# A change to a kernel

A Trainium2 kernel in Tile for eight cores. Each change is traced through the code before it is run; then its result is given, and at the end why.

## The inputs

From the reference program:

~~~python
D_MODEL = 1024
BATCH = 1
SEQ = 1024
DEPTH = 2
EPS = 1e-6
N_EVEN = (DEPTH + 1) // 2
N_ODD = DEPTH // 2
CONV_WIDTH = D_MODEL // 2
CONV_KERNEL = 31
MLSTM_HEADS = 4
MLSTM_HEAD_DIM = (D_MODEL // 2) // MLSTM_HEADS
MLSTM_WIDTH = MLSTM_HEADS * MLSTM_HEAD_DIM
MLSTM_QK_CONV = 4
MLSTM_CHUNK = 64
EVEN_IN = 2 * CONV_WIDTH + 4 * MLSTM_WIDTH + 2 * MLSTM_HEADS
GLA_HEADS = 4
GLA_KEY_DIM = (D_MODEL // 2) // GLA_HEADS
GLA_VAL_DIM = D_MODEL // GLA_HEADS
GLA_KW = GLA_HEADS * GLA_KEY_DIM
GLA_VW = GLA_HEADS * GLA_VAL_DIM
GLA_GATE_RANK = 16
GLA_TAU = 16.0
GLA_CHUNK = 64
ODD_IN = 2 * GLA_KW + 2 * GLA_VW + GLA_GATE_RANK
FFN_HIDDEN = -(-8 * D_MODEL // (3 * 256)) * 256
kernel_name = "hybrid_conv_mlstm_gla_trunk"
~~~

The reference program's inputs, by name, type and shape, before any split over the cores:

~~~text
x: bfloat16 [1, 1024, 1024]
mix_norm_g: bfloat16 [2, 1024]
ffn_norm_g: bfloat16 [2, 1024]
ffn_w1: bfloat16 [2, 1024, 2816]
ffn_w3: bfloat16 [2, 1024, 2816]
ffn_w2: bfloat16 [2, 2816, 1024]
ev_w_in: bfloat16 [1, 1024, 3080]
ev_conv_w: bfloat16 [1, 31, 512]
ev_conv_b: bfloat16 [1, 512]
ev_ln_g: bfloat16 [1, 512]
ev_ln_b: bfloat16 [1, 512]
ev_qk_conv_w: bfloat16 [1, 4, 1024]
ev_qk_conv_b: bfloat16 [1, 1024]
ev_gate_b: bfloat16 [1, 8]
ev_head_g: bfloat16 [1, 512]
ev_w_out: bfloat16 [1, 1024, 1024]
od_w_in: bfloat16 [1, 1024, 3088]
od_gate_w2: bfloat16 [1, 16, 512]
od_gate_b: bfloat16 [1, 512]
od_head_g: bfloat16 [1, 1024]
od_w_out: bfloat16 [1, 1024, 1024]
final_norm_g: bfloat16 [1024]
~~~

## The kernel

This version passes the check below. Parts that the changes do not touch are left out, as marked.

~~~python
import math
import concourse.bass as bass
from concourse import mybir
from concourse import masks
from concourse.libnrt import PhysicalAddress, logical_to_physical_core_id
from concourse.kernels.custom_comms.subchip_allgather import get_dma_mask_from_physical
F32 = mybir.dt.float32
BF = mybir.dt.bfloat16
U8 = mybir.dt.uint8
ACT = mybir.ActivationFunctionType
OP = mybir.AluOpType
AX = mybir.AxisListType
ET = mybir.EngineType
P = 128
T = 1024
D = 1024
HID = 2816
NH = HID // 128
# ... lines 19 to 34 left out
def body(tc, ins, outs):
    nc = tc.nc
    cm = [
        tc.sbuf_pool(name="const", bufs=1),
        tc.sbuf_pool(name="keep", bufs=1),
# ... lines 40 to 44 left out
    const, keep, ffw, xp, work, psp = [c.__enter__() for c in cm]
# ... lines 46 to 54 left out
    class Exchanges:
# ... lines 56 to 79 left out
        def p2p(self, sends, sources, acquire):
            recv = self.sem()
            want = set()
            for arm in tc.SwitchCoreId([ET.Pool]):
# ... lines 84 to 88 left out
                want.add(sum(bin(get_dma_mask_from_physical(phys(arm, q), phys(arm, rank))).count("1") for q in sources(rank)))
            (count,) = want
            return lambda: self.cc.wait_inc(recv, count, acquire=acquire)
        def close(self):
            self.cm.__exit__(None, None, None)
# ... lines 94 to 96 left out
    def load(out, in_):
        d = nc.sync.dma_start(out=out, in_=in_)
        if gate[0] is not None:
# ... lines 100 to 102 left out
    xt = act.tile([P, 8, D], BF, name="xt", tag="xt")
# ... lines 104 to 143 left out
    xo = keep.tile([P, D], BF, name="xo")
    load(xo[:], x[bass.ds(pid * P, P), :])
    def bcast(ap1d, n, name):
        t = keep.tile([P, n], BF, name=name)
# ... lines 148 to 154 left out
    wo1 = [keep.tile([P, 4, D], BF, name="wo1%d" % i, tag=("wo", "wob")[i]) for i in range(2)]
# ... lines 156 to 158 left out
    class Pieces:
# ... lines 160 to 183 left out
        def load_x(self, count):
            if self.t4 is None:
# ... lines 186 to 204 left out
    nc.gpsimd.tensor_tensor(out=id2[:], in0=ident[:, 0:64], in1=ident[:, 64:128], op=OP.add)
# ... lines 206 to 217 left out
    def split(hi, lo, src):
        nc.vector.tensor_copy(hi, src)
        nc.vector.tensor_tensor(out=lo, in0=src, in1=hi, op=OP.subtract)
# ... lines 221 to 242 left out
    def pair_tiles(name):
        fTo = keep.tile([P, 8, 128], BF, name="fTo" + name, tag="fTo")
        XS = keep.tile([P, 2, 512], F32, name="XS" + name, tag="XS")
        RS = keep.tile([P, 3], F32, name="RS" + name, tag="RS")
# ... lines 247 to 249 left out
    def front(i):
# ... lines 251 to 254 left out
        junk = work.tile([P, D], BF, name="junk", tag="junk", bufs=1)
        nc.scalar.activation(out=junk[:], in_=xt[:, i, :], func=ACT.Square, scale=float(D ** -0.5), accum_out=st8[:, i : i + 1])
    def rs_half(hf):
        s = slice(4 * hf, 4 * hf + 4)
        nc.gpsimd.tensor_scalar(out=rs8[:, s], in0=st8[:, s], scalar1=EPS, scalar2=None, op0=OP.add)
        pow_rs(rs8[:, s])
        split(rsh[:, s], rsl[:, s], rs8[:, s])
    def rsr_half(hf):
        s = slice(4 * hf, 4 * hf + 4)
# ... lines 264 to 268 left out
    def fold(eng, a, b):
        if eng is nc.vector:
# ... lines 271 to 281 left out
    def vog_out(i2, pv):
        s = slice(2 * i2, 2 * i2 + 2)
# ... lines 284 to 300 left out
    def conv_th(cz):
        th = act.tile([64, 512], BF, name="th", tag="th", bufs=2)
        nc.scalar.activation(out=th[:], in_=cz[64:128, :], func=ACT.Tanh, scale=0.5)
        return cz, th
    def conv_u(hf, cz, th):
        for ph in range(2):
            nc.vector.scalar_tensor_tensor(
# ... lines 308 to 311 left out
                op0=OP.add,
# ... lines 313 to 326 left out
    def qk_bias(pq):
        xb_ = act.tile([P, 512], F32, name="xq", tag="cz", bufs=2)
        nc.vector.tensor_scalar(out=xb_[:], in0=pq[:], scalar1=prm[:, 41:42], scalar2=None, op0=OP.add)
        th = act.tile([P, 512], BF, name="tq", tag="tq", bufs=2)
        nc.scalar.activation(out=th[:], in_=xb_[:], func=ACT.Tanh, scale=0.5)
        return xb_, th
    def qk_silu(hf, xb_, th):
        return nc.vector.scalar_tensor_tensor(out=qo[:, 512 * hf : 512 * hf + 512], in0=th[:], scalar=1.0, in1=xb_[:], op0=OP.add, op1=OP.mult)
    def warm(n, rhs=None):
        rhs = zeros[:] if rhs is None else rhs
# ... lines 337 to 378 left out
    nc.vector.tensor_tensor(out=gt[:], in0=gt[:], in1=gb[:].unsqueeze(1).to_broadcast([P, 8, 2]), op=OP.add)
# ... lines 380 to 386 left out
    nc.scalar.activation(out=gl_[:], in_=gabs[:], func=ACT.Exp, scale=-1.0)
    nc.scalar.activation(out=gl_[:], in_=gl_[:], func=ACT.Ln, bias=1.0)
    nc.scalar.activation(out=tog, in_=tog, func=ACT.Tanh, scale=0.5)
# ... lines 390 to 393 left out
    nc.vector.tensor_tensor_scan(out=incl[:], data0=ones[:, 0:8], data1=logf[:], initial=0.0, op0=OP.mult, op1=OP.add)
# ... lines 395 to 402 left out
    split(ach[:], acl[:], acol[:])
# ... lines 404 to 439 left out
    for hf in range(2):
        t = slice(4 * hf, 4 * hf + 4)
        nc.gpsimd.tensor_tensor(out=md[hf][:], in0=Mbv[:, t, :], in1=big[:].unsqueeze(1).to_broadcast([P, 4, P]), op=OP.add)
        nc.gpsimd.tensor_tensor(out=md[hf][:], in0=md[hf][:], in1=acol[:, t].unsqueeze(2).to_broadcast([P, 4, P]), op=OP.subtract)
    def dw_off(j, hf):
        c0, c1 = max(128 * j + 128, 512 * hf), 512 * hf + 512
        nc.scalar.activation(out=DW[:, 1024 * j + c0 : 1024 * j + c1], in_=Mb[:, c0:c1], func=ACT.Exp, scale=-1.0, bias=acol[:, j : j + 1])
    def dw_diag(hf):
        t = slice(4 * hf, 4 * hf + 4)
        nc.scalar.activation(out=DW[:].rearrange("p (j c) -> p j c", c=1152)[:, t, 0:P], in_=md[hf][:], func=ACT.Exp, scale=-1.0)
# ... lines 450 to 467 left out
    def max_sum(hf, mj):
        w = 64
        while w > 1:
            nc.gpsimd.tensor_tensor(out=mj[:, :, 0:w], in0=mj[:, :, 0:w], in1=mj[:, :, w : 2 * w], op=OP.add)
            w //= 2
        nc.gpsimd.tensor_tensor(out=em[:, 4 * hf : 4 * hf + 4].unsqueeze(2), in0=mj[:, :, 0:1], in1=mj[:, :, 1:2], op=OP.add)
# ... lines 474 to 480 left out
    nc.gpsimd.tensor_tensor(out=em[:], in0=bcum[:], in1=em[:], op=OP.add)
# ... lines 482 to 491 left out
    def conv_dw(hf, ms=range(16), pcv=None):
        pcv = pcv or ps([P, 256])
        for m in ms:
            nc.tensor.matmul(pcv[:], lhsT=wd[:, m, :, :].rearrange("p a b -> p (a b)"), rhs=ust[:, 256 * hf + m : 256 * hf + m + 256], start=(m == 0), stop=(m == 15))
        return pcv
    def conv_bias(hf, pcv):
        o = slice(256 * hf, 256 * hf + 256)
        for ph in range(2):
            c = slice(64 * ph, 64 * ph + 64)
            if hf == 0:
                nc.scalar.activation(out=cc2[:, o, ph], in_=pcv[c, :], func=ACT.Identity, bias=prm[c, 32:33])
            else:
                nc.vector.tensor_scalar(out=cc2[:, o, ph], in0=pcv[c, :], scalar1=prm[c, 32:33], scalar2=None, op0=OP.add)
# ... lines 505 to 516 left out
    SC = 0.25 * float(128 ** -0.5)
    def score(j, c0, c1, on_act):
        score_out(score_mm(j, c0, c1), on_act)
# ... lines 520 to 523 left out
    def score_out(sc, on_act):
        pS, j, c0, c1 = sc
        w = c1 - c0
        o = slice(poff[j] + c0 - 128 * j, poff[j] + c1 - 128 * j)
        d = slice(1024 * j + c0, 1024 * j + c1)
        if on_act:
            a = 4608 + 512 * (nscr[0] % 6)
            nscr[0] += 1
            nc.scalar.activation(out=PTS[:, a : a + w], in_=pS[:, 0:w], func=ACT.Copy, scale=SC)
# ... lines 533 to 537 left out
    sqh = work.tile([P, 8, 64], BF, name="sqh", tag="junk", bufs=1)
# ... lines 539 to 548 left out
    def av_out(hf):
        p = po[hf]
        s = slice(4 * hf, 4 * hf + 4)
# ... lines 552 to 559 left out
        nc.vector.scalar_tensor_tensor(out=hn[:, s, :], in0=tog[:, s, :], scalar=1.0, in1=hm[:], op0=OP.add, op1=OP.mult)
        na = 4 if hf == 0 else 2
        for ii in range(na):
            i = 4 * hf + ii
            nc.scalar.activation(out=sqh[:, i, :], in_=hn[:, i, :], func=ACT.Square, accum_out=ss1[:, i : i + 1])
# ... lines 565 to 567 left out
        for ii in range(na, 4):
            i = 4 * hf + ii
            nc.vector.scalar_tensor_tensor(out=sqh[:, i, :], in0=hn[:, i, :], scalar=1.0, in1=hn[:, i, :], op0=OP.mult, op1=OP.mult, accum_out=ss1[:, i : i + 1])
        yield
        split(payh[:, s, 64], payh[:, s, 65], ss1[:, s])
        yield
    catT = keep.tile([P, 8, 128], BF, name="catT1", tag="catT")
# ... lines 575 to 591 left out
    nc.scalar.activation(out=em[:], in_=em[:], func=ACT.Exp, scale=-1.0)
# ... lines 593 to 603 left out
    nc.scalar.activation(out=PTS[:, 7680:8192], in_=rccf, func=ACT.Identity, scale=1.0 / 512, accum_out=cst[:, 0:1])
    nc.gpsimd.tensor_scalar(out=cst[:, 1:2], in0=cst[:, 0:1], scalar1=-float(512 ** -0.5), scalar2=None, op0=OP.mult)
    nc.scalar.activation(out=PTS[:, 7680:8192], in_=rccf, func=ACT.Square, scale=float(512 ** -0.5), bias=cst[:, 1:2], accum_out=cst[:, 2:3])
# ... lines 607 to 610 left out
    nc.gpsimd.tensor_scalar(out=cst[:, 3:4], in0=cst[:, 2:3], scalar1=EPS, scalar2=None, op0=OP.add)
# ... lines 612 to 627 left out
    for r in range(4):
        nc.scalar.activation(out=catT[:, r, :], in_=pun[:, r, :], func=ACT.Silu, scale=prm[:, 43 + r : 44 + r], bias=prm[:, 47 + r : 48 + r])
    OPC = [(0, 512), (512, 768), (768, 1024)]
    def op_mm(py, catT, wo, rs, pieces=range(3)):
# ... lines 632 to 635 left out
    def resid(py, res, rs, n, xn, xb, st2):
        c = slice(512 * n, 512 * n + 512)
        for o in (xb, xn):
            if o is None:
                continue
            if rs is None:
                nc.vector.tensor_tensor(out=o[:, c], in0=py[:], in1=res[:, c], op=OP.add)
            else:
                nc.vector.scalar_tensor_tensor(out=o[:, c], in0=py[:], scalar=rs, in1=res[:, c], op0=OP.mult, op1=OP.add)
        junk = work.tile([P, D], BF, name="junk", tag="junk", bufs=1)
        nc.scalar.activation(out=junk[:, 0:512], in_=xn[:, c], func=ACT.Square, scale=float(D ** -0.5), accum_out=st2[:, n : n + 1])
    def rs_of(sa, sb):
        rs = keep.tile([P, 1], F32, name="rs1", tag="rs1", bufs=2)
        nc.vector.tensor_scalar(out=rs[:], in0=sa, scalar1=sb, scalar2=EPS, op0=OP.add, op1=OP.add)
        pow_rs(rs[:])
        return rs
    def outproj(py, mm, res, l, name):
        xn = keep.tile([P, D], F32, name="xr" + name, tag="xa")
        xb = work.tile([P, D], BF, name="xb", tag="xb")
        st2 = work.tile([P, 2], F32, name="st2", tag="st2")
        fT = keep.tile([P, 8, 128], BF, name="fT" + name, tag="fT")
        def add(j):
            a, b = OPC[j]
            nc.vector.tensor_tensor(out=xb[:, a:b], in0=py[j][:], in1=res[:, a:b], op=OP.add)
# ... lines 660 to 665 left out
        def evac(j, pt, k):
# ... lines 667 to 670 left out
            else:
                nc.scalar.activation(out=fT[:, k, :], in_=o, func=ACT.Copy, scale=g)
        mm(0)
        add(0)
        mm(1)
        add(1)
# ... lines 677 to 683 left out
        add(2)
# ... lines 685 to 692 left out
        for (a, b), p in zip(OPC, py):
            nc.vector.tensor_tensor(out=xn[:, a:b], in0=p[:], in1=res[:, a:b], op=OP.add)
# ... lines 695 to 697 left out
            junk = work.tile([P, D], BF, name="junk", tag="junk", bufs=1)
            nc.scalar.activation(out=junk[:, 0:512], in_=xn[:, a : a + 512], func=ACT.Square, scale=float(D ** -0.5), accum_out=st2[:, a // 512 : a // 512 + 1])
        return xn, fT, st2
# ... lines 701 to 704 left out
    nc.vector.tensor_reduce(out=s4[:], in_=ssv, axis=AX.XY, op=OP.add)
    nc.vector.tensor_scalar(out=s4[:], in0=s4[:], scalar1=1.0 / 128, scalar2=EPS, op0=OP.mult, op1=OP.add)
# ... lines 707 to 719 left out
    def ffn(pcs, fT, st_in, xin, pair, open_group, after, cuts, name, hook):
        exA, fTo, XS, RS = pair
        gT = keep.tile([P, 2, NC, 128], BF, name="gT" + name, tag="gT")
        wait_f = exA.p2p(lambda rank: [(rank ^ 1, fTo[:], fT[:])], lambda rank: [rank ^ 1], [fTo[:]])
        pabs = {}
        def mm(j, own):
            if own:
                pabs[j] = ps([P, 2, 2, 128])
            for wi_ in range(2):
                w = pcs.tiles[2 * (j // 2) + wi_]
                c = slice(128 * (j % 2), 128 * (j % 2) + 128)
# ... lines 731 to 745 left out
        split(hl[:, 0, 0:1], hl[:, 1, 0:1], rs[:])
# ... lines 747 to 749 left out
        exA.close()
        split(hl[:, 0, 1:2], hl[:, 1, 1:2], RS[:, 2:3])
        rr = keep.tile([P, 2, 128], F32, name="rr", tag="rr")
# ... lines 753 to 761 left out
        ex, GT = open_group()
        hook(0)
        def post(i):
            j0, j1 = GP[i]
            acq = [GT[t][:, NC * h + j0 : NC * h + j1, :] for t in range(2) for h in range(2)]
            def sends(rank):
                m = rank % 2
                o = slice(NC * m + j0, NC * m + j1)
                return [(r, GT[t][:, o, :], gT[:, t ^ m, j0:j1, :]) for r in (rank ^ 1, rank) for t in range(2)]
            return ex.p2p(sends, lambda rank: [rank, rank, rank ^ 1, rank ^ 1], acq)
# ... lines 772 to 803 left out
        xn = keep.tile([P, 2, 512], F32, name="xf" + name, tag="xb")
        xn_all.append(xn)
        pend = []
        pys = {}
        def run(t, a, b, pieces):
# ... lines 809 to 819 left out
            if 2 in pieces:
                pend.append((t, a, b, py, XS[:, t, a:b], RS[:, t : t + 1], xn[:, t, a:b], ex))
        for t in range(2):
            mine = [c for c in cuts if c[0] == t]
            for phase in ([(0, 1), (2,)] if t == 0 else [(0, 1, 2)]):
                for c in mine:
                    run(*c, phase)
        after(*pend.pop())
        return xn
# ... lines 829 to 842 left out
    def halves(t, B):
        return t.rearrange("p (b two c) -> p b two c", two=2, c=B)
    def consts2():
        gp.tensor_copy(Wk[:, 0, :], tri[:])
        gp.tensor_tensor(out=Wk[:, 1, :], in0=ones[:], in1=tri[:], op=OP.subtract)
        for n_, B in ((2, 64), (3, 32)):
            blockdiag(B)
            gp.tensor_copy(halves(Wk[:, n_, :], B)[:, :, 0, :], halves(lb[:], B)[:, :, 0, :])
            gp.tensor_copy(halves(Wk[:, n_, :], B)[:, :, 1, :], halves(tb[:], B)[:, :, 1, :])
        gp.tensor_copy(bm[:], tb[:])
        blockdiag(16)
        gp.tensor_scalar(out=halves(Wb[:], 16)[:, :, 0, :], in0=halves(lb[:], 16)[:, :, 0, :], scalar1=-1.0, scalar2=None, op0=OP.mult)
        gp.tensor_copy(halves(Wb[:], 16)[:, :, 1, :], halves(tb[:], 16)[:, :, 1, :])
# ... lines 856 to 859 left out
    fb = tc.sbuf_pool(name="ffb", bufs=1, reuse_waits="tile")
    ffb = fb.__enter__()
    def load_b(pcs, n):
        while len(pcs.tiles) < len(pcs.src) and n:
            pcs.load(ffb, 1, "b%d" % len(pcs.tiles))
            n -= 1
    def tiles_GT(name):
        return [ffb.tile([P, NH, 128], BF, name="GT%s%d" % (name, t)) for t in range(2)]
    w2v_ = ins["od_w_in"][0].rearrange("(k p) n -> p k n", p=P)
    w2 = keep.tile([P, 8, 384], BF, name="w2")
    wgl = keep.tile([P, 4, 16], BF, name="wgl")
# ... lines 871 to 895 left out
    wo2 = [keep.tile([P, 4, D], BF, name="wo2%d" % i, tag=("wo", "wob")[i]) for i in range(2)]
    wov = ins["od_w_out"][0].rearrange("(r p) n -> p r n", p=P)
    nT = [keep.tile([P, 512], BF, name="nT%d" % n) for n in range(2)]
    nR = keep.tile([P, 2, 18], BF, name="nR")
    hR = hp.tile([P, 8, 2, 18], BF, name="hR")
    xres = keep.tile([P, 2, 512], F32, name="xres")
# ... lines 902 to 907 left out
    st2f = keep.tile([P, 3], F32, name="st2f")
# ... lines 909 to 912 left out
    def gather(t, a, b, py, xin, rs, xn, ex):
# ... lines 914 to 916 left out
        nc.vector.scalar_tensor_tensor(out=xb[:, a:b], in0=py[:], scalar=rs, in1=xin, op0=OP.mult, op1=OP.add)
# ... lines 918 to 923 left out
        gate[0] = ex.send(h2[t][:, :, a:b], nT[t][:, a:b], **AG)
        nc.vector.scalar_tensor_tensor(out=xn, in0=py[:], scalar=rs, in1=xin, op0=OP.mult, op1=OP.add)
        junk = work.tile([P, D], BF, name="junk", tag="junk", bufs=1)
        c = CUT0.index((t, a, b))
        nc.scalar.activation(out=junk[:, 0 : b - a], in_=xn, func=ACT.Square, scale=float(D ** -0.5), accum_out=st2f[:, c : c + 1])
        if b == 512 and t == 1:
# ... lines 930 to 935 left out
            nc.vector.tensor_tensor(out=st2f[:, 1:2], in0=st2f[:, 1:2], in1=st2f[:, 2:3], op=OP.add)
# ... lines 937 to 939 left out
            gate[0] = ex.send(hR[:].rearrange("p r t c -> p r (t c)"), nR[:].rearrange("p t c -> p (t c)"), **AG)
            xa = xn_all[0]
            ex.p2p(lambda rank: [(rank - rank % 2 + q, xres[:, rank % 2, :], xa[:, q, :]) for q in range(2)], lambda rank: [rank, rank ^ 1], [xres[:]])()
            ex.close()
    def open0():
        GT = tiles_GT("0")
# ... lines 946 to 991 left out
    def z_out(pv, r):
        t = slice(r, r + 3, 2)
# ... lines 994 to 1000 left out
    def logits(hf):
# ... lines 1002 to 1007 left out
        nc.scalar.activation(out=ab[:], in_=ab[:], func=ACT.Exp, scale=-1.0)
# ... lines 1009 to 1013 left out
    def gate_exp(hf):
        t = slice(4 * hf, 4 * hf + 4)
        ers[hf] = act.tile([P, 4, 128], F32, name="er", tag="f32", bufs=3)
        nc.scalar.activation(out=ers[hf][:], in_=zt[:, t, 128:256], func=ACT.Exp, scale=-1.0)
    def gate_sig(hf):
        er = ers[hf]
        nc.scalar.activation(out=er[:], in_=er[:], func=ACT.Ln, bias=1.0)
        nc.scalar.activation(out=er[:], in_=er[:], func=ACT.Exp, scale=-1.0)
    def gate_mul(hf):
        t = slice(4 * hf, 4 * hf + 4)
# ... lines 1024 to 1038 left out
    def kinds(hf):
        for i in range(4 * hf, 4 * hf + 4):
            pe = ps([P, 4, 128])
            nc.tensor.matmul(pe[:], lhsT=la[:, i, :], rhs=Wk[:], start=True, stop=True)
            nc.scalar.activation(out=EX[:, i, :, :], in_=pe[:], func=ACT.Exp, scale=IT)
# ... lines 1044 to 1051 left out
    def base(hf, clb):
        s = slice(4 * hf, 4 * hf + 4)
        for e, sc in ((eb[1], -IT), (eb[0], IT)):
            nc.scalar.activation(out=e[:, s, :], in_=clb[:], func=ACT.Exp, scale=sc)
    def mul(out, a, b, eng=nc.vector):
        eng.tensor_tensor(out=out, in0=a, in1=b, op=OP.mult)
    def mul_kb(hf):
        t = slice(4 * hf, 4 * hf + 4)
        mul(kb[:, t, :], k3[:, t, :], EX[:, t, 1, :])
    def mul_qb(hf):
        t = slice(4 * hf, 4 * hf + 4)
        mul(qb[:, t, :], q3[:, t, :], EX[:, t, 0, :], nc.gpsimd)
    def mul_k(hf):
        t = slice(4 * hf, 4 * hf + 4)
# ... lines 1066 to 1069 left out
    def mul_q(hf, eng):
        t = slice(4 * hf, 4 * hf + 4)
# ... lines 1072 to 1075 left out
    def dec_out(hf):
        t = slice(4 * hf, 4 * hf + 4)
        nc.vector.tensor_copy(dec[:, t].unsqueeze(2), EX[:, t, 0, 127:128])
    def mul_bk(hf):
        t = slice(4 * hf, 4 * hf + 4)
        mul(bk[:, t, :], k3[:, t, :], eb[1][:, t, :])
    def mul_bq(hf, eng):
        t = slice(4 * hf, 4 * hf + 4)
# ... lines 1084 to 1106 left out
    def near_out(hf, pB):
        s = slice(4 * hf, 4 * hf + 4)
# ... lines 1109 to 1115 left out
    def states(hf, pkv):
        for ii in range(4 if hf == 0 else 3):
            i = 4 * hf + ii
            Sn = act.tile([P, 128], F32, name="S", tag="S", bufs=3)
            if Sf[0] is None:
                nc.vector.tensor_copy(Sn[:], pkv[:, ii, :])
            else:
                nc.vector.scalar_tensor_tensor(out=Sn[:], in0=Sf[0][:], scalar=dec[:, i : i + 1], in1=pkv[:, ii, :], op0=OP.mult, op1=OP.add)
# ... lines 1124 to 1136 left out
    def o_out(hf, pos):
        t = slice(4 * hf, 4 * hf + 4)
        sq2 = act.tile([P, 4, 128], BF, name="sq2", tag="sq2")
        def square(ii):
            i = 4 * hf + ii
            nc.scalar.activation(out=sq2[:, ii, :], in_=pos[ii // 2][:, ii % 2, :], func=ACT.Square, accum_out=ss2[:, i : i + 1])
# ... lines 1143 to 1151 left out
        split(pay2[:, t, 128], pay2[:, t, 129], ss2[:, t])
    A, B = range(4), range(4, 8)
# ... lines 1154 to 1157 left out
    nc.vector.tensor_reduce(out=ssg[:].rearrange("p (q t) -> p q t", t=2), in_=hv[:, :, :, :, 0:2], axis=AX.XY, op=OP.add)
    nc.scalar.activation(out=rsg[:], in_=ssg[:], func=ACT.Ln, bias=eps_t[:])
    nc.scalar.activation(out=rsg[:], in_=rsg[:], func=ACT.Exp, scale=-0.5)
    for t in range(2):
        nc.vector.tensor_tensor(out=glr[:, t::2, :], in0=hv[:, :, t, 0, 2:18], in1=hv[:, :, t, 1, 2:18], op=OP.add)
    nc.vector.tensor_tensor(out=glb[:], in0=glr[:], in1=rsg[:].unsqueeze(2).to_broadcast([P, 8, 16]), op=OP.mult)
    gl_t(0)
    split(rsh2[:], rsl2[:], rsg[:])
# ... lines 1166 to 1184 left out
    z_out(pv02, 0)
    pe1 = kinds(1)
    mul_kb(0)
    mul_k(0)
    dec_out(0)
    mul_qb(0)
    mul_q(0, nc.gpsimd)
    clb1 = base_clip(pe1)
    ktrans(0)
    mul_bk(0)
    mul_bq(0, nc.vector)
    pv13 = z_mm(1)
    base(1, clb1)
    mul_kb(1)
    mul_qb(1)
    mul_q(1, nc.gpsimd)
    mul_k(1)
    dec_out(1)
    z_out(pv46, 4)
    ktrans(1)
    pA0 = far_mm(0)
    pB0 = near_mm(0)
    far_out(0, pA0)
    z_out(pv13, 1)
    pv57 = z_mm(5, None, (0,))
    pkv0 = kv_mm(0)
    z_mm(5, pv57, (1,))
    gate_exp(0)
    st = states(0, pkv0)
    next(st)
    mul_bk(1)
    next(st)
    mul_bq(1, nc.vector)
    next(st)
    next(st)
    gate_sig(0)
    gate_mul(0)
    pA1 = far_mm(1)
    pB1 = near_mm(1)
    z_out(pv57, 5)
    far_out(1, pA1)
    pkv1 = kv_mm(1)
    near_out(0, pB0)
    gate_exp(1)
    st = states(1, pkv1)
    next(st)
    near_out(1, pB1)
    next(st)
    next(st)
    gate_sig(1)
    gate_mul(1)
    po0 = o_mm(0)
    o_out(0, po0)
    po1 = o_mm(1)
    warm(10)
    o_out(1, po1)
    gate[0] = ex3.send(rc2[:], pay2[:], **A2A)
    ff1.load_x(1)
    r4 = act.tile([P, 4], F32, name="r4")
    ssv = rc2[:].rearrange("p (h a) o -> p h a o", a=2)[:, :, :, 128:130]
    nc.vector.tensor_reduce(out=r4[:], in_=ssv, axis=AX.XY, op=OP.add)
    nc.scalar.activation(out=r4[:], in_=r4[:], func=ACT.Ln, scale=1.0 / (256 * 128), bias=eps_t[:])
    nc.scalar.activation(out=r4[:], in_=r4[:], func=ACT.Exp, scale=-0.5, bias=lnb[:])
    cat2 = act.tile([P, 8, 128], BF, name="cat2", tag="la")
    for h in range(4):
        nc.vector.tensor_scalar(out=cat2[:, 2 * h : 2 * h + 2, :], in0=rc2[:, 2 * h : 2 * h + 2, 0:128], scalar1=r4[:, h : h + 1], scalar2=None, op0=OP.mult)
    warm(5, rc2[:, 0:3, :].rearrange("p a b -> p (a b)"))
    catT2 = keep.tile([P, 8, 128], BF, name="catT2", tag="catT")
    pts = []
    for b in range(2):
        pt = ps([P, 4, 128], BF)
        for rr in range(4):
            nc.tensor.transpose(pt[:, rr, :], cat2[:, 4 * b + rr, :], ident[:])
        pts.append(pt)
    for b in range(2):
        g = prm[:, 56 + 4 * b : 60 + 4 * b].unsqueeze(2).to_broadcast([P, 4, 128])
        nc.vector.tensor_tensor(out=catT2[:, 4 * b : 4 * b + 4, :], in0=pts[b][:], in1=g, op=OP.mult)
    py2 = [ps([P, b - a]) for a, b in OPC]
    x3, fT1, sty = outproj(py2, lambda j: op_mm(py2, catT2, wo2, range(8), [j]), xres[:].rearrange("p a b -> p (a b)"), 1, "2")
    m2.__exit__(None, None, None)
# ... lines 1265 to 1274 stand in the diff
        f = fall2[t]
        recv = ex.cc.sems[3 + t]
        for arm in tc.SwitchCoreId([ET.Pool]):
            rank = arm.logical % 8
            pa = PhysicalAddress.from_phys(phys(arm, 0), node_id=arm.node_id_4)
            mask = get_dma_mask_from_physical(arm.pa.phys, pa.phys)
            if rank:
                ex.cc.remote_dma(f[:, rank // 2, rank % 2, a:b], fo[t][:, a:b], remote_sem=recv, pid=pa.pnc, routing_id=pa.rid, dma_engine_mask=mask)
# ... lines 1283 to 1327 stand in the diff
    def open1():
        GT = tiles_GT("1")
        for f in fall2:
            nc.gpsimd.memset(f[:], 0.0)
        return Exchanges([GT[0][:], GT[1][:], fall2[0][:], fall2[1][:]], 5), GT
    ffn(ff1, fT1, sty, x3, (ex3, *pair1), open1, final, CUT1, "1", hook1)
    fb.__exit__(None, None, None)
    for c in reversed(cm):
        c.__exit__(None, None, None)
~~~

## The check

Each version is built for the chip and then run in the instruction-level simulator with its race detector on. The run must end, and the outputs must be finite and agree with the reference within bounds. A version can fail by a data race, a semaphore race, a deadlock, NaN or inf, wrong values, a read of memory that it has not written, or a refusal by the build. The simulator fills memory that was never written with NaN and refuses most reads of bytes that still belong to an earlier tile. Tile gives a tile its slot at its first write; tiles of one tag take their slots in the order in which the code first writes them, while other ready work may be reordered; a deadlock over slots is found when the kernel is built.

## Change 1, to the kernel above

~~~diff
--- before.py
+++ after.py
@@ -1265,10 +1265,9 @@
     hpc.__exit__(None, None, None)
     fb = tc.sbuf_pool(name="ffb1", bufs=1, reuse_waits="tile")
     ffb = fb.__enter__()
-    fall2 = [ffb.tile([P, 4, 2, 514], BF, name="fall%d" % t) for t in range(2)]
+    fall2 = [ffb.tile([P, 4, 2, 518], BF, name="fall%d" % t) for t in range(2)]
     fo = [f[:, 0, 0, :] for f in fall2]
     fscaled = [ffb.tile([P, 4, D], BF, name="fs%d" % t) for t in range(2)]
-    st3 = keep.tile([P, 2, 3], F32, name="st3")
     rf = keep.tile([P, 2, 4], F32, name="rf")
     ov = outs[0][0].rearrange("(q t p) c -> p q t c", p=P, t=2)
     def tail(t, ex, a, b, waits):
@@ -1283,45 +1282,49 @@
             if rank == 0 and waits:
                 count = sum(bin(get_dma_mask_from_physical(phys(arm, r_), phys(arm, 0))).count("1") for r_ in range(1, 8))
                 ex.cc.wait_inc(recv, waits * count, acquire=[f[:]])
-    CUT1 = [(0, 0, 256), (0, 256, 512), (1, 0, 192), (1, 192, 384), (1, 384, 512)]
+    CUT1 = [(0, 0, 256), (0, 256, 512), (1, 0, 192), (1, 192, 432), (1, 432, 512)]
     def final(t, a, b, py, xin, rs, xn, ex):
         nc.vector.scalar_tensor_tensor(out=xn, in0=py[:], scalar=rs, in1=xin, op0=OP.mult, op1=OP.add)
         nc.vector.tensor_tensor(out=fo[t][:, a:b], in0=xn, in1=gfin[:, a:b], op=OP.mult)
         junk = work.tile([P, D], BF, name="junk", tag="junk", bufs=1)
         mine = [c[1] for c in CUT1 if c[0] == t]
         j = mine.index(a)
-        nc.scalar.activation(out=junk[:, 0 : b - a], in_=xn, func=ACT.Square, scale=float(D ** -0.5), accum_out=st3[:, t, j : j + 1])
+        ss = fo[t][:, 512 + 2 * j : 514 + 2 * j].bitcast(F32)
+        if t == 1 and b == 512:
+            nc.vector.scalar_tensor_tensor(out=junk[:, 0 : b - a], in0=xn, scalar=1.0 / D, in1=xn, op0=OP.mult, op1=OP.mult, accum_out=ss)
+        else:
+            nc.scalar.activation(out=junk[:, 0 : b - a], in_=xn, func=ACT.Square, scale=float(D ** -0.5), accum_out=ss)
         if b < 512:
             tail(t, ex, a, b, 0)
-            if t == 1 and j == 1:
-                scale(0, (0,), 4)
             return
-        nc.vector.tensor_reduce(out=st3[:, t, 0:1], in_=st3[:, t, 0 : len(mine)], axis=AX.X, op=OP.add)
-        split(fo[t][:, 512:513], fo[t][:, 513:514], st3[:, t, 0:1])
-        tail(t, ex, a, 514, len(mine))
-        if t == 1:
-            ex.close()
-        if t == 1:
-            scale(0, (1,), 4)
-            scale(0, (2, 3), 4)
-        factors(t)
-        if t == 1:
-            scale(1, (0,), 1)
-            scale(1, (1,), 2)
-            scale(1, (2, 3), 3)
+        tail(t, ex, a, 512 + 2 * len(mine), len(mine))
+        if t == 0:
+            factors(0)
+            scale(0, (0,), 0)
+            return
+        ex.close()
+        scale(0, (1,), 4)
+        scale(0, (2, 3), 4)
+        factors(1)
+        scale(1, (0,), 1, (0, 1))
+        scale(1, (1,), 2)
+        scale(1, (2, 3), 3)
     def factors(t):
-        nc.vector.tensor_reduce(out=rf[:, t, :], in_=fall2[t][:, :, :, 512:514], axis=AX.XY, op=OP.add)
+        nc.vector.tensor_reduce(out=rf[:, t, :], in_=fall2[t][:, :, :, 512 : 512 + 2 * len([c for c in CUT1 if c[0] == t])].bitcast(F32), axis=AX.XY, op=OP.add)
         nc.scalar.activation(out=rf[:, t, :], in_=rf[:, t, :], func=ACT.Ln, bias=eps_t[:])
         nc.scalar.activation(out=rf[:, t, :], in_=rf[:, t, :], func=ACT.Exp, scale=-0.5)
-    def scale(t, qs, on_act):
-        for q in qs:
-            i = fall2[t][:, q, :, 0:512]
-            o = fscaled[t][:, q, :].rearrange("p (m c) -> p m c", m=2)
-            if q < on_act:
-                nc.vector.tensor_scalar(out=o, in0=i, scalar1=rf[:, t, q : q + 1], scalar2=None, op0=OP.mult)
-            else:
-                nc.scalar.activation(out=o, in_=i, func=ACT.Copy, scale=rf[:, t, q : q + 1])
-        nc.sync.dma_start(out=ov[:, qs[0] : qs[-1] + 1, t, :], in_=fscaled[t][:, qs[0] : qs[-1] + 1, :])
+    def scale(t, qs, on_act, halves=(None,)):
+        for m in halves:
+            ms = slice(0, 2) if m is None else slice(m, m + 1)
+            for q in qs:
+                i = fall2[t][:, q, ms, 0:512]
+                o = fscaled[t][:, q, :].rearrange("p (m c) -> p m c", m=2)[:, ms, :]
+                if q < on_act:
+                    nc.vector.tensor_scalar(out=o, in0=i, scalar1=rf[:, t, q : q + 1], scalar2=None, op0=OP.mult)
+                else:
+                    nc.scalar.activation(out=o, in_=i, func=ACT.Copy, scale=rf[:, t, q : q + 1])
+            c = slice(0, D) if m is None else slice(512 * m, 512 * m + 512)
+            nc.sync.dma_start(out=ov[:, qs[0] : qs[-1] + 1, t, c], in_=fscaled[t][:, qs[0] : qs[-1] + 1, c])
     def hook1(i):
         if i == 3:
             nc.scalar.preload_act_table_set("natural_log_exp_and_others")
~~~

### Trace

1. The hunks, in order.
- `fall2` becomes `[P, 4, 2, 518]` BF instead of 514. `fo` still views slot (0, 0).
- `st3` is deleted from `keep`.
- `CUT1` moves the last boundary of t=1 from 384 to 432.
- `final` writes each partial sum as F32 into `fo[t][:, 512+2j : 514+2j]`. The last cut of t=1 squares on VectorE. The final reduce and `split` go.
- The last `tail` sends up to `512 + 2 * len(mine)`.
- `factors(0)` and `scale(0, (0,), 0)` run at the end of t=0. The t=1 end closes `ex`, then scales.
- `factors` reduces a bitcast F32 view.
- `scale` gains `halves` and column slices.

2. Indices of the sums. For t=0, `mine` is [0, 256], so j=0 uses 512:514 and j=1 uses 514:516. For t=1, `mine` is [0, 192, 432], giving 512:514, 514:516 and 516:518. The width 518 is exactly reached. The first tails send 0:256 for t=0, and 0:192 and 192:432 for t=1. The last tails send 256:516 and 432:518. Every data column and every sum is sent once, and the j=0 sum leaves with the last tail, after it was written.

3. Is the F32 view aligned? One slot is 518 x 2 = 1036 bytes, or 259 words, and the sums begin 1024 bytes into it. Slot k starts at 1036k, a multiple of 4. The outer steps of 518 and 1036 bf16 elements become 259 and 518 words. `fo[t][:, 512:514].bitcast(F32)` is `[P, 1]`, which fits `accum_out`. The Trainium skill's SBUF page requires an operand to start at a multiple of its element size, and that holds given a word-aligned tile start. Columns 512:516 of all slots give `[P, 4, 2, 2]`, and 512:518 give `[P, 4, 2, 3]`. `axis=AX.XY` reduces both to `[P, 4]`, the shape of `rf[:, t, :]`.

4. Are the sums the same quantity? ScalarE computes (x * D^-0.5)^2 and accumulates it. VectorE computes (x * 1/D) * x and accumulates it. Both give sum(x^2)/D. Adding 2 cores x n cuts gives the mean square over 1024 columns: m=0 and m=1 each carry 512. Previously each slot carried a high and a low bf16 part whose sum was the same number. `Ln` with the bias `eps_t`, then `Exp` with -0.5, finishes as before. The VectorE form has one output stream, a legal F32 accumulator and both inputs in the same `xn`, so they start on the same quadrant.

5. Who writes each byte that `factors` reads? `open1` does `nc.gpsimd.memset(f[:], 0.0)` over the whole enlarged tile before `Exchanges` is built with both `fall2` tiles. On a nonzero rank the slots that nobody fills hold zero, so `Ln` gets eps there, not zero. On rank 0, slots 1 to 7 come from the tails and slot 0 from local writes. t=0 columns 516:518 are zero and are not read. This closes.

6. Does the memset or local staging race with the remote writes? The remote destination for ranks 1 to 7 is slot `rank // 2, rank % 2`, never (0, 0). Rank 0's `fo` writes are therefore disjoint from arriving data. On a sender, the j=1 sum at 514:516 is written while the send of 0:256 may still be reading, which is disjoint too. The sum at 512:514 is not within the earlier sends, whose upper ends are 256, 192 and 432.

7. Semaphore counts. For t=0 there are 2 tails per sender and `waits` is 2. For t=1 there are 3 and `waits` is 3. The wait is `waits * count` with `count` summed over ranks 1 to 7. Each t has its own `ex.cc.sems[3 + t]`, and the only wait comes at the total. The number of cuts did not change, so no partial total is awaited. `ex.close()` still follows the t=1 tail.

8. Does the earlier `scale(0, (0,), 0)` form a cycle? It needs `rf[:, 0, 0:1]`, so it waits for rank 0's acquire of `fall2[0]`. That needs the t=0 tails of ranks 1 to 7. In the printed order each sender issues those before its t=1 end, and the only receiver wait in `tail` is on rank 0. `factors(0)` already stood at this place, so ScalarE and VectorE met this wait earlier too. The new SP output DMA follows the ScalarE copy; nothing printed makes a sender need it. Lines 809-819 are left out, but the printed operands show no return from rank 0's t=0 result to a sender.

9. Reads by `scale` against writes. `scale` reads 0:512 of `fall2[0]` after `wait_inc(..., acquire=[f[:]])`. Nothing writes `fall2[0]` again: t=1 uses `fall2[1]`. With `on_act=0`, ScalarE does q=0 as `ACT.Copy` with a `[P, 1]` scale pointer. For t=0, q=1,2,3 use VectorE with 4. For t=1, q=0, 1 and 2 are below 1, 2 and 3 and use VectorE, and q=3 uses ScalarE. Every q has one writer into `fscaled`.

10. The halves. With m=0, `ms` is 0:1, the input is `[P, 1, 512]`, the output columns are 0:512, and the DMA writes those columns. m=1 covers 512:1024. With `None`, `c` is 0:1024. The output blocks are q=0; q=1; q=2,3 for each t, so all rows and columns are written once. The parameter `halves` shadows the helper only inside `scale`.

11. The new widths. The t=1 groups are 192, 240 and 80 columns, each below the 512 fp32 of a PSUM bank. `junk[:, 0 : b - a]` fits in D. Its one slot now has a VectorE writer for the last cut, and Tile orders that after the ScalarE writer. How the omitted body of `run` slices weights cannot be checked; the cuts still partition 0:512. The growth is 64 bytes per `fall2` tile before padding, and `st3` leaves.

12. Can the bit pattern cause trouble on the way? `remote_dma(f[..., a:b], fo[t][:, a:b])` moves BF elements, and 512:518 now hold halves of F32 words. A low half may have all eight bf16 exponent bits set, about one value in 256. Across 128 partitions and many sums some will. Source and destination dtypes are equal, so the transfer is a plain copy and the bits survive. `factors` reads only F32, and `scale` reads 0:512, so no arithmetic sees those halves as bf16. Whether the simulator inspects moved bf16 values for NaN is not shown. That is the main remaining risk, and it would show as E.

13. Weighing. No certain fault stands. The riskiest new access is the bitcast F32 sum carried through a BF remote DMA. It is closed in value by the matching `.bitcast(F32)` in `factors` and in order by `acquire=[f[:]]`. The forecast is a pass, with a NaN check on the copied halves as the leading alternative.

Verdict before the run: it passes the check (chance of passing: 66 in 100).

### Result

The version produced NaN or inf.

~~~text
concourse.bass_interp.WorkerFailure: Worker process crashed during simulation: 3 (exit code 1), 4 (exit code 1), 5 (exit code 1), 8 (exit code 1)
Worker 3 raised bass_rust.NonfiniteError: fall0_14387 has 2 nan elements, 0.006009615384615385%
(The other workers' errors are in this exception's `raised`, and on stderr.)
~~~

## Trying a fix

Step 12 named this risk: 2 of 33280 elements are 0.006009615384615385%, and 128 x (516 - 256) = 33280 is the last `tail` send of `fall0`, read as BF. The repair must move the same bytes as F32, at the `remote_dma` line that serves every send, `fall1` included.

~~~diff
--- before.py
+++ after.py
@@ -1279,5 +1279,5 @@
             mask = get_dma_mask_from_physical(arm.pa.phys, pa.phys)
             if rank:
-                ex.cc.remote_dma(f[:, rank // 2, rank % 2, a:b], fo[t][:, a:b], remote_sem=recv, pid=pa.pnc, routing_id=pa.rid, dma_engine_mask=mask)
+                ex.cc.remote_dma(f[:, rank // 2, rank % 2, a:b].bitcast(F32), fo[t][:, a:b].bitcast(F32), remote_sem=recv, pid=pa.pnc, routing_id=pa.rid, dma_engine_mask=mask)
             if rank == 0 and waits:
                 count = sum(bin(get_dma_mask_from_physical(phys(arm, r_), phys(arm, 0))).count("1") for r_ in range(1, 8))
~~~

Every bound (0, 192, 256, 432, 512 + 2n) and slot step is even, so both views are whole words. A pair of finite bf16 values makes a finite F32, because the upper half holds the exponent, and the sums are finite F32. Bytes, masks and counts stay. The new risks are a refusal of the view by `remote_dma` and a fault in the t=1 tail that the NaN hid; neither seems likely. Chance of passing: 87 in 100.

The patched version passed the check.

The run confirms that the F32 views on `remote_dma` build and that both tails pass; it was not run on a chip. The patch only quiets the check: the same bytes go to the same slots under the same counts, and nothing of the change is given up. "The repair must move the same bytes as F32" is too strong: finite high and low parts, as the removed `split` wrote, would do too.

## Why change 1 failed

The rule that decides the case follows from the two runs: the simulator tests the source of a `remote_dma` for finiteness in the dtype of its access pattern, even though the move computes nothing. Before the change `split` wrote finite bf16 high and low parts, so the same `remote_dma` line met no such pattern.

Only the checker objects, not a chip: both operands have the same dtype, and the Trainium skill's DMA page describes the default operation as a memcpy and treats a cast as needing differing dtypes, so the bits arrive unchanged and `factors` reads them as F32 (not run).

The trace in hindsight. Step 12 found the mechanism and left it open: "Whether the simulator inspects moved bf16 values for NaN is not shown." Step 13 then called the access closed in value, said that no certain fault stands and forecast a pass.

The estimate was not carried through. With "about one value in 256", t=0 gives 256 low halves per core and t=1 gives 128 x 3 = 384, so over the seven cores that send (`if rank:`) a NaN or inf pattern in some transfer is nearly certain. That left the forecast resting on whether the simulator looks at moved values. The printed slice `512 + 2 * len(mine)` and the tile dtype BF gave the count. Step 4 treated the removed `split` only as an equivalent encoding, although it also kept every moved value a real bf16 number. Its words "whose sum was the same number" also hold only up to rounding, because the low part was itself rounded to bf16. The patched version keeps the F32 sums and gives the move the dtype in which they are finite.

The columns, semaphore totals and shapes counted in steps 2, 3 and 7 stand.

To carry over. Treat every `remote_dma` in the simulator as a finiteness check of its source in the dtype of its access pattern, even if nothing computes on the values in that dtype. Where a change moves the bits of one dtype as another float dtype, ask whether they are finite in the dtype of the move; for F32 bits moved as bf16, expect about one NaN or inf pattern in 256 low halves.
